# Widening the first 58 expert up-projection slabs, with a ScalarE copy, a GpSimd add and a later Gelu in place of the direct Gelu from PSUM

A Trainium2 kernel in raw Bass, reviewed for correctness before it was run.

## The reference

~~~python
import math
import jax, jax.numpy as jnp
from jax import lax
import numpy as np
D_MODEL = 1024
BATCH = 1
SEQ = 256
DEPTH = 2
EPS = 1e-6
MIX_DIM = D_MODEL
CONV_DIM = MIX_DIM // 2
CONV_GROUPS = 8
CONV_K = 3
LSTM_HEADS = 4
LSTM_DIM = MIX_DIM - CONV_DIM
LSTM_DH = LSTM_DIM // LSTM_HEADS
CHUNK = 128
OFF_XIN = 0
OFF_B = OFF_XIN + CONV_DIM
OFF_C = OFF_B + CONV_DIM
OFF_Q = OFF_C + CONV_DIM
OFF_K = OFF_Q + LSTM_DIM
OFF_V = OFF_K + LSTM_DIM
OFF_O = OFF_V + LSTM_DIM
OFF_IF = OFF_O + LSTM_DIM
IN_COLS = OFF_IF + 2 * LSTM_HEADS
N_MEM = 256
X_HEADS = 4
X_DH = D_MODEL // X_HEADS
P_HEADS = 8
N_KEYS = 128
N_EXPERTS = N_KEYS * N_KEYS
P_QDIM = 256
P_HALF = P_QDIM // 2
TOPK = 16
PEER_BLOCK = 128
kernel_name = 'hybrid_conv_mlstm_peer_block'
def rms_norm(x, g):
    xf = x.astype(jnp.float32)
    y = xf * lax.rsqrt(jnp.mean(xf * xf, axis=-1, keepdims=True) + EPS)
    return (y * g.astype(jnp.float32)).astype(x.dtype)
def mlstm_chunkwise(q, k, v, i_pre, f_pre):
    B, S, H, DH = q.shape
    NC = S // CHUNK
    f32 = jnp.float32
    def to_chunks(a):
        return a.astype(f32).reshape(B, NC, CHUNK, H, DH).transpose(1, 0, 3, 2, 4)
    def gate_chunks(a):
        return a.astype(f32).reshape(B, NC, CHUNK, H).transpose(1, 0, 3, 2)
    qc = to_chunks(q)
    kc = to_chunks(k) * (DH ** -0.5)
    vc = to_chunks(v)
    ig = gate_chunks(i_pre)
    bcum = jnp.cumsum(jax.nn.log_sigmoid(gate_chunks(f_pre)), axis=-1)
    mask = jnp.tril(jnp.ones((CHUNK, CHUNK), dtype=bool))
    def step(carry, inp):
        C, n, m = carry
        q_, k_, v_, i_, b_ = inp
        D = b_[..., :, None] - b_[..., None, :] + i_[..., None, :]
        D = jnp.where(mask, D, -jnp.inf)
        inter = b_ + m[..., None]
        m_t = jnp.maximum(inter, jnp.max(D, axis=-1))
        Dw = jnp.exp(D - m_t[..., None])
        iw = jnp.exp(inter - m_t)
        s = jnp.einsum('bhtd,bhsd->bhts', q_, k_) * Dw
        num = jnp.einsum('bhts,bhsv->bhtv', s, v_) + iw[..., None] * jnp.einsum('bhvk,bhtk->bhtv', C, q_)
        den = jnp.sum(s, axis=-1) + iw * jnp.einsum('bhtk,bhk->bht', q_, n)
        h = num / jnp.maximum(jnp.abs(den), jnp.exp(-m_t))[..., None]
        bL = b_[..., -1]
        gsum = bL[..., None] - b_ + i_
        m_new = jnp.maximum(bL + m, jnp.max(gsum, axis=-1))
        wdec = jnp.exp(bL + m - m_new)
        ws = jnp.exp(gsum - m_new[..., None])
        C_new = wdec[..., None, None] * C + jnp.einsum('bhsv,bhsk->bhvk', v_ * ws[..., None], k_)
        n_new = wdec[..., None] * n + jnp.einsum('bhs,bhsk->bhk', ws, k_)
        return (C_new, n_new, m_new), h
    init = (jnp.zeros((B, H, DH, DH), f32), jnp.zeros((B, H, DH), f32), jnp.zeros((B, H), f32))
    _, hs = lax.scan(step, init, (qc, kc, vc, ig, bcum))
    return hs.transpose(1, 0, 3, 2, 4).reshape(B, S, H, DH)
def hybrid_mixer(h, w_in, b_if, conv_w, conv_b, g_head, w_out):
    B, S, _ = h.shape
    z = h @ w_in
    xin = z[..., OFF_XIN:OFF_B]
    bg = z[..., OFF_B:OFF_C]
    cg = z[..., OFF_C:OFF_Q]
    q = z[..., OFF_Q:OFF_K].reshape(B, S, LSTM_HEADS, LSTM_DH)
    k = z[..., OFF_K:OFF_V].reshape(B, S, LSTM_HEADS, LSTM_DH)
    v = z[..., OFF_V:OFF_O].reshape(B, S, LSTM_HEADS, LSTM_DH)
    o = jax.nn.sigmoid(z[..., OFF_O:OFF_IF])
    gates = z[..., OFF_IF:] + b_if
    i_pre = gates[..., :LSTM_HEADS]
    f_pre = gates[..., LSTM_HEADS:]
    u = cg * xin
    c = lax.conv_general_dilated(u, conv_w[:, None, :], window_strides=(1,), padding=[(CONV_K - 1, 0)],
                                 dimension_numbers=('NWC', 'WIO', 'NWC'), feature_group_count=CONV_DIM)
    y_conv = bg * (c + conv_b)
    ht = mlstm_chunkwise(q, k, v, i_pre, f_pre).reshape(B, S, LSTM_DIM)
    hl = (o.astype(jnp.float32) * ht).reshape(B, S, LSTM_HEADS, LSTM_DH)
    hl = hl * lax.rsqrt(jnp.mean(hl * hl, axis=-1, keepdims=True) + EPS)
    y_lstm = (hl.reshape(B, S, LSTM_DIM) * g_head.astype(jnp.float32)).astype(h.dtype)
    return jnp.concatenate([y_conv, y_lstm], axis=-1) @ w_out
def memory_cross_attention(h, memn, w_xq, w_xk, w_xv, w_xo):
    B, S, _ = h.shape
    q = (h @ w_xq).reshape(B, S, X_HEADS, X_DH)
    k = (memn @ w_xk).reshape(B, N_MEM, X_HEADS, X_DH)
    v = (memn @ w_xv).reshape(B, N_MEM, X_HEADS, X_DH)
    s = jnp.einsum('bshd,bmhd->bhsm', q, k).astype(jnp.float32) * (X_DH ** -0.5)
    p = jax.nn.softmax(s, axis=-1).astype(h.dtype)
    out = jnp.einsum('bhsm,bmhd->bshd', p, v).reshape(B, S, D_MODEL)
    return out @ w_xo
def peer_ffn(h, w_pq, sub_keys, u_experts, v_experts):
    B, S, D = h.shape
    blocks = h.reshape(-1, PEER_BLOCK, D)
    def block(xb):
        q = (xb @ w_pq).reshape(PEER_BLOCK, P_HEADS, 2, P_HALF)
        sc = jnp.einsum('thpc,hpkc->thpk', q, sub_keys)
        sv, si = lax.top_k(sc, TOPK)
        cand = (sv[..., 0, :, None] + sv[..., 1, None, :]).reshape(PEER_BLOCK, P_HEADS, TOPK * TOPK)
        cid = (si[..., 0, :, None] * N_KEYS + si[..., 1, None, :]).reshape(PEER_BLOCK, P_HEADS, TOPK * TOPK)
        fv, fi = lax.top_k(cand, TOPK)
        eid = jnp.take_along_axis(cid, fi, axis=-1)
        g = jax.nn.softmax(fv.astype(jnp.float32), axis=-1).astype(xb.dtype)
        ue = jnp.take(u_experts, eid, axis=0)
        ve = jnp.take(v_experts, eid, axis=0)
        a = jax.nn.gelu(jnp.einsum('thkd,td->thk', ue, xb), approximate=False)
        return jnp.einsum('thk,thkd->td', g * a, ve)
    return lax.map(block, blocks).reshape(B, S, D)
def setup_inputs(seed: int = 0) -> dict:
    key = jax.random.key(seed)
    ks = jax.random.split(key, 24)
    def nrm(k, shape, scale):
        return jax.random.normal(k, shape, jnp.float32) * scale
    x = nrm(ks[0], (BATCH, SEQ, D_MODEL), 1.0)
    mem = nrm(ks[1], (BATCH, N_MEM, D_MODEL), 1.0)
    g_mix = 1.0 + nrm(ks[2], (DEPTH, D_MODEL), 0.02)
    w_in = nrm(ks[3], (DEPTH, D_MODEL, IN_COLS), D_MODEL ** -0.5)
    b_i = nrm(ks[4], (DEPTH, LSTM_HEADS), 0.1)
    b_f = 3.0 + nrm(ks[5], (DEPTH, LSTM_HEADS), 0.1)
    b_if = jnp.concatenate([b_i, b_f], axis=-1)
    conv_w = nrm(ks[6], (DEPTH, CONV_K, CONV_DIM), CONV_K ** -0.5)
    conv_b = nrm(ks[7], (DEPTH, CONV_DIM), 0.02)
    g_head = 1.0 + nrm(ks[8], (DEPTH, LSTM_DIM), 0.02)
    w_out = nrm(ks[9], (DEPTH, MIX_DIM, D_MODEL), MIX_DIM ** -0.5)
    g_xattn = 1.0 + nrm(ks[10], (DEPTH, D_MODEL), 0.02)
    g_mem = 1.0 + nrm(ks[11], (DEPTH, D_MODEL), 0.02)
    w_xq = nrm(ks[12], (DEPTH, D_MODEL, D_MODEL), D_MODEL ** -0.5)
    w_xk = nrm(ks[13], (DEPTH, D_MODEL, D_MODEL), D_MODEL ** -0.5)
    w_xv = nrm(ks[14], (DEPTH, D_MODEL, D_MODEL), D_MODEL ** -0.5)
    w_xo = nrm(ks[15], (DEPTH, D_MODEL, D_MODEL), D_MODEL ** -0.5)
    g_ffn = 1.0 + nrm(ks[16], (DEPTH, D_MODEL), 0.02)
    w_pq = nrm(ks[17], (DEPTH, D_MODEL, P_HEADS * P_QDIM), D_MODEL ** -0.5)
    sub_keys = nrm(ks[18], (DEPTH, P_HEADS, 2, N_KEYS, P_HALF), P_HALF ** -0.5)
    u_experts = nrm(ks[19], (DEPTH, N_EXPERTS, D_MODEL), D_MODEL ** -0.5)
    v_experts = nrm(ks[20], (DEPTH, N_EXPERTS, D_MODEL), 0.25)
    g_final = 1.0 + nrm(ks[21], (D_MODEL,), 0.02)
    return {'x': x, 'mem': mem, 'g_mix': g_mix, 'w_in': w_in, 'b_if': b_if, 'conv_w': conv_w,
            'conv_b': conv_b, 'g_head': g_head, 'w_out': w_out, 'g_xattn': g_xattn, 'g_mem': g_mem,
            'w_xq': w_xq, 'w_xk': w_xk, 'w_xv': w_xv, 'w_xo': w_xo, 'g_ffn': g_ffn, 'w_pq': w_pq,
            'sub_keys': sub_keys, 'u_experts': u_experts, 'v_experts': v_experts, 'g_final': g_final}
def reference(x, mem, g_mix, w_in, b_if, conv_w, conv_b, g_head, w_out, g_xattn, g_mem,
              w_xq, w_xk, w_xv, w_xo, g_ffn, w_pq, sub_keys, u_experts, v_experts, g_final):
    for l in range(DEPTH):
        h = rms_norm(x, g_mix[l])
        x = x + hybrid_mixer(h, w_in[l], b_if[l], conv_w[l], conv_b[l], g_head[l], w_out[l])
        h = rms_norm(x, g_xattn[l])
        x = x + memory_cross_attention(h, rms_norm(mem, g_mem[l]), w_xq[l], w_xk[l], w_xv[l], w_xo[l])
        h = rms_norm(x, g_ffn[l])
        x = x + peer_ffn(h, w_pq[l], sub_keys[l], u_experts[l], v_experts[l])
    return rms_norm(x, g_final)
_drawn_inputs = setup_inputs
def setup_inputs(seed=0):
    import zlib
    import numpy as np
    out = dict(_drawn_inputs(seed))
    spreads = {}
    factors = {'g_xattn': 7.31, 'g_mem': 5.779, 'g_final': 7.542, 'g_ffn': 3.146}
    for name, (base, spread) in spreads.items():
        noise = np.random.default_rng([zlib.crc32(name.encode()), seed]).standard_normal(out[name].shape)
        drawn = base * np.exp(spread * noise) if base else spread * noise
        out[name] = __import__('jax').numpy.asarray(drawn.astype(out[name].dtype))
    for name, factor in factors.items():
        out[name] = (out[name] * factor).astype(out[name].dtype)
    return out
~~~

## The kernel before

This version passed the check below.

Parts that the change does not touch are left out, as marked.

~~~python
from contextlib import ExitStack
import concourse.bass as bass
from concourse import mybir
FP32 = mybir.dt.float32
F32R = mybir.dt.float32r
BF16 = mybir.dt.bfloat16
U32 = mybir.dt.uint32
ALU = mybir.AluOpType
ACT = mybir.ActivationFunctionType
AX = mybir.AxisListType
ds = bass.ds
P = 128
D = 1024
KB = D // P
T = 256
TB = T // P
NMEM = 256
DEPTH = 2
EPS = 1e-6
LH = 4
LSTM_SCALE = 128 ** -0.5
XH = 4
X_SCALE = 256 ** -0.5
PH = 8
SETS = 2 * PH
TOPK = 16
NKEYS = 128
LOWEST = -3.4028234663852886e38
IN_SLABS, K_SLABS, OUT_SLABS, Q_SLABS, XV_SLABS, XO_SLABS, PQ_SLABS = 28, 8, 8, 8, 8, 8, 16
U_SLABS = V_SLABS = 128
IN_AT = 0
K1_AT = IN_AT + IN_SLABS
OUT_AT = K1_AT + K_SLABS // 2
K2_AT = OUT_AT + OUT_SLABS
Q_AT = K2_AT + K_SLABS // 2
XV_AT = Q_AT + Q_SLABS
XO_AT = XV_AT + XV_SLABS
PQ_AT = XO_AT + XO_SLABS
U_AT = PQ_AT + PQ_SLABS
V_AT = U_AT + U_SLABS
SLABS = V_AT + V_SLABS
Z_Q, Z_K, Z_V, Z_O, Z_B, Z_U, Z_C = range(0, IN_SLABS, 4)
Z_ORDER = (12, 16, 20, 24, 0, 8, 4)
RING = 4
IN_EV, K_EV = 0, IN_SLABS
Q_EV = K_EV + K_SLABS
PQ_EV = Q_EV + Q_SLABS
U_EV = PQ_EV + PQ_SLABS
ACT_EVS = U_EV + U_SLABS
Q_HALF = IN_SLABS
PQ_HALF = Q_HALF + Q_SLABS
HALVES = PQ_HALF + PQ_SLABS
DVE_EVS = OUT_SLABS + XO_SLABS
G_MIX, G_MEM, G_XATTN, G_FFN = 0, 8, 16, 24
G_HEAD, CONV_W, CONV_B, B_IF, W_IF = 32, 36, 48, 52, 60
N_PARAM = W_IF + KB * 8
USE_MIX, USE_MEM, USE_Y, USE_XATTN, USE_AO, USE_FFN, USES = range(7)
XN_INDEX = {USE_MIX: 0, USE_MEM: 1, USE_Y: 2, USE_XATTN: 3, USE_FFN: 4}
XN_USES = len(XN_INDEX)
PRE_MIX, PRE_FFN = 0, 1
X_PARTS = 4
SUM_MIX, SUM_MEM, SUM_OUT, SUM_XO, SUMS = 0, 3, 6, 12, 18
CHUNKED = 2 * KB
NORM_MIX, NORM_MEM, NORM_XATTN, NORM_FFN, NORMS = range(5)
WHOLE = 2
GROUPS = T // 4
HOT_AT = 60
RET_AT = 58
EXP_AT = 48
TAIL_AT = HOT_AT + GROUPS
WIDE_AT = HOT_AT - 2
WIDE = TAIL_AT - WIDE_AT
EARLY = RING - 1
H_SLOTS = 2
PARTS = 3
TEMPS = 88
LO_EVERY = 1.9
CAND = ((0, 2, 16), (2, 6, 8), (8, 8, 1))
N_CAND = sum(na * nb for _, na, nb in CAND)
# ... lines 80 to 94 left out
def trunk(nc, x, mem, slabs, params, sub_keys, out):
    ctx = ExitStack()
    with ctx:
        base = (nc.sbuf_base + 63) // 64 * 64
        limit = nc.sbuf_usable_end
        ctx.enter_context(nc.sbuf_tensor("arena", [P, (limit - base - 64) // 4], FP32))
        top = [base]
        def at(name, offset, shape, dt=FP32):
            return nc.alloc_sbuf_tensor_at(name, shape, dt, offset=offset)
        def sb(name, shape, dt=FP32):
# ... lines 105 to 109 left out
            assert top[0] <= limit, name
            return t
        raw = sb("raw", [P, RING, D])
        w_hi = sb("w_hi", [P, RING, KB, P], F32R)
        w_lo = sb("w_lo", [P, RING, KB, P], F32R)
        x_at = top[0]
        xT = sb("xT", [P, KB, T])
        act_at = top[0]
        act_2 = sb("act_2", [P, 2, KB, T], F32R)
        act_hi, act_lo = act_2[:, 0], act_2[:, 1]
        y_nat = [at(f"y_nat{b}", act_at + (2 * b + 1) * RING * T * 4, [P, 2, 512]) for b in range(TB)]
        h_in = at("h_in", act_at + RING * T * 4, [P, RING, T])
        hot_col = at("hot_col", x_at, [P, 2, P, 2], BF16)
        hot_row = at("hot_row", x_at + 2048, [P, 2, PARTS, P, 2], BF16)
        h_out = at("h_out", x_at + 6144, [P, H_SLOTS, T])
        early_hi = at("early_hi", x_at, [P, EARLY, T], F32R)
        early_in = at("early_in", x_at + EARLY * T * 4, [P, EARLY, T])
        early_lo = at("early_lo", x_at + EARLY * T * 4, [P, EARLY, T], F32R)
        ident = sb("ident", [P, P])
        eps = sb("eps", [P, 1])
        warm = sb("warm", [P, 1])
        ones = sb("ones", [P, P])
        tri = sb("tri", [P, P])
        iota = at("iota", top[0], [P, P, 2], BF16)
        top[0] += P * 2 * 2
        par_at = top[0]
        par = sb("par", [P, N_PARAM])
        wif_hi = sb("wif_hi", [P, KB, 8], F32R)
        wif_lo = sb("wif_lo", [P, KB, 8], F32R)
        row_is = at("row_is", par_at, [P, 2, P, 2], BF16)
        assert top[0] - par_at >= 4 * P * 2
# ... lines 141 to 219 left out
        h_park = nc.dram_tensor("h_park", (NKEYS, P, T), FP32, kind="Internal").ap()
        x_park = nc.dram_tensor("x_park", (P, KB, T), FP32, kind="Internal").ap()
        ps = ctx.enter_context(nc.psum_tensor("ps", [P, 8, 512], FP32))
        def pair(b0, n):
            return ps[:, b0:b0 + n // 2, :].rearrange("p b (i t) -> p (b i) t", i=2)
        def sem(name):
            return ctx.enter_context(nc.semaphore(name))
        raw_loaded = [sem(f"raw_loaded{j}") for j in range(RING)]
        lo_ready = [sem(f"lo_ready{j}") for j in range(RING)]
        h_stored = [sem(f"h_stored{j}") for j in range(H_SLOTS)]
        h_loaded = [sem(f"h_loaded{j}") for j in range(RING)]
        x_parked, x_back = sem("x_parked"), sem("x_back")
        hi_ready, slab_done = sem("hi_ready"), sem("slab_done")
        act_evac, dve_evac = sem("act_evac"), sem("dve_evac")
        half_out, u_half, u_sum = sem("half_out"), sem("u_half"), sem("u_sum")
        x_loaded = [sem(f"x_loaded{m}") for m in range(X_PARTS)]
        x_ffn, par_first, par_loaded = sem("x_ffn"), sem("par_first"), sem("par_loaded")
        mem_loaded, keys_loaded, out_stored = sem("mem_loaded"), sem("keys_loaded"), sem("out_stored")
        consts, const_step, pool_step = sem("consts"), sem("const_step"), sem("pool_step")
        sq_ready, ms_ready, xn_ready = sem("sq_ready"), sem("ms_ready"), sem("xn_ready")
        root_ready, hroot_ready, d2_ready = sem("root_ready"), sem("hroot_ready"), sem("d2_ready")
        act_hi_ready, act_ready = sem("act_hi_ready"), sem("act_ready")
        wif_hi_ready, wif_ready, gates_mm = sem("wif_hi_ready"), sem("wif_ready"), sem("gates_mm")
        g_row_ready, gates_tr = sem("g_row_ready"), sem("gates_tr")
        nf_ready, lnf_ready, ls_ready = sem("nf_ready"), sem("lnf_ready"), sem("ls_ready")
        cum_ready, r_ready, rows_mm = sem("cum_ready"), sem("r_ready"), sem("rows_mm")
        eb_ready, e_ready, bc_mm, pre_hi_ready = sem("eb_ready"), sem("e_ready"), sem("bc_mm"), sem("pre_hi_ready")
        pre_ready, scaled, y_done, summed = sem("pre_ready"), sem("scaled"), sem("y_done"), sem("summed")
        v2_ready, diag_ready, hr_mm = sem("v2_ready"), sem("diag_ready"), sem("hr_mm")
        v_tr, v_nat_ready = sem("v_tr"), sem("v_nat_ready")
        vmem_mm, vmem_act, vmem_dve, sq_chunk = sem("vmem_mm"), sem("vmem_act"), sem("vmem_dve"), sem("sq_chunk")
# ... lines 251 to 270 left out
        def _(sp):
            def load(j, slab):
                sp.dma_start(raw[:, j, :], slab).then_inc(raw_loaded[j], 16)
            sp.dma_start(par[:], params[0]).then_inc(par_first, 16)
            load(0, slabs[0])
# ... lines 276 to 283 left out
            def store_h(layer, g, j, n):
                sp.wait_ge(act_evac, layer * ACT_EVS + U_EV + RING + g * RING + (n + 1))
                settle(sp)
                sp.dma_start(h_park[ds(g * RING + n, 1)].rearrange("o p t -> (o p) t"),
                             h_out[:, j % H_SLOTS, :]).then_inc(h_stored[j % H_SLOTS], 16)
            def load_h(row, j):
                sp.dma_start(h_in[:, j, :], h_park[row].rearrange("o p t -> (o p) t")).then_inc(h_loaded[j], 16)
            for layer in range(DEPTH):
# ... lines 292 to 308 left out
                for j in range(RING):
                    next_slab(layer, U_AT, last, j)
                    store_h(layer, last, (j - H_SLOTS) % RING, j - H_SLOTS)
                    if j == 0:
                        sp.wait_ge(gate_mm, (layer + 1) * GROUPS + 1)
                        settle(sp)
                        for s in range(H_SLOTS):
                            sp.wait_ge(h_stored[s], layer * (U_SLABS // H_SLOTS * 16) + RING // H_SLOTS * 16 + 16)
                            settle(sp)
                        for n in range(EARLY):
# ... lines 319 to 321 left out
                for s in range(H_SLOTS):
                    sp.wait_ge(h_stored[s], (layer + 1) * (U_SLABS // H_SLOTS * 16) + 16)
                    settle(sp)
                sp.wait_ge(slab_done, layer * SLABS + V_AT)
                settle(sp)
                load_h(ds(EARLY, 1), EARLY)
# ... lines 328 to 335 left out
                load_h(ds(RING + EARLY, 1), EARLY)
                sp.wait_ge(slab_done, layer * SLABS + V_AT + EARLY)
                settle(sp)
                sp.dma_start(xT[:], x_park).then_inc(x_back, 16)
# ... lines 340 to 353 left out
        def _(pool):
            nc.gpsimd.memset(ident[:], 0.0).then_inc(const_step, 1)
            nc.gpsimd.memset(ones[:], 1.0).then_inc(const_step, 1)
            nc.gpsimd.memset(eps[:], EPS).then_inc(consts, 1)
            pool.wait_ge(const_step, 2)
            nc.gpsimd.affine_select(out=ident[:], in_=ident[:], compare_op=ALU.not_equal, fill=1.0,
                                    base=0, pattern=[[-1, P]], channel_multiplier=1).then_inc(consts, 1)
            nc.gpsimd.affine_select(out=tri[:], in_=ones[:], compare_op=ALU.is_ge, fill=0.0,
                                    base=0, pattern=[[1, P]], channel_multiplier=-1).then_inc(consts, 1)
            nc.gpsimd.iota(iota[:], [[1, P], [0, 2]], base=0, channel_multiplier=0,
                           allow_small_or_imprecise_dtypes=True).then_inc(consts, 1)
            def scale(dst, count, evacs, xns):
                pool.wait_ge(xn_ready, xns)
                pool.wait_ge(act_evac, evacs)
                for i in range(count):
                    last = nc.gpsimd.tensor_tensor(dst[:, i, :], dst[:, i, :], rstd_pre[:], ALU.mult)
                last.then_inc(scaled, 1)
            def sum_halves(layer, at0, squares):
                pool.wait_ge(sq_ready, layer * WHOLE + squares)
                for i, n in enumerate((4, 2, 1)):
                    if i:
                        pool.wait_ge(summed, layer * SUMS + at0 + i)
                    dst = sq_sum[:].unsqueeze(1) if n == 1 else sq[:, 0:n, :]
                    nc.gpsimd.tensor_tensor(dst, sq[:, 0:n, :], sq[:, n:2 * n, :], ALU.add).then_inc(summed, 1)
            def sum_chunks(layer, at0, chunks):
                for n in range(1, KB - 1):
                    pool.wait_ge(sq_chunk, layer * CHUNKED + chunks + n + 1)
                    if n > 1:
                        pool.wait_ge(summed, layer * SUMS + at0 + n - 1)
                    nc.gpsimd.tensor_tensor(sq_sum[:], sq[:, 0, :] if n == 1 else sq_sum[:], sq[:, n, :],
                                            ALU.add).then_inc(summed, 1)
            for layer in range(DEPTH):
                sum_halves(layer, SUM_MIX, 1)
                pool.wait_ge(slab_done, layer * SLABS + 2)
                pool.dma_start(memT[:], mem).then_inc(mem_loaded, 16)
                sum_halves(layer, SUM_MEM, 2)
                scale(zT, 2 * RING, layer * ACT_EVS + 2 * RING + RING, layer * (2 * XN_USES) + 2 * XN_INDEX[USE_MIX] + 1)
                sum_chunks(layer, SUM_OUT, 0)
                pool.wait_ge(slab_done, layer * SLABS + XO_AT)
                pool.dma_start(skT[:], sub_keys[ds(layer, 1)].rearrange("o p s k -> (o p) s k")).then_inc(keys_loaded, 16)
                sum_chunks(layer, SUM_XO, OUT_SLABS)
                scale(qpT, 2 * RING, layer * ACT_EVS + PQ_EV + 2 * RING + RING, layer * (2 * XN_USES) + 2 * XN_INDEX[USE_FFN] + 1)
                pool.wait_ge(act_ready, (layer + 1) * (2 * USES))
                settle(pool)
                pool.wait_ge(hot_row_ready, (layer + 1) * GROUPS + 1)
                settle(pool)
                pool.dma_start(par[:], params[ds(layer + 1, 1)].rearrange("o p f -> (o p) f")).then_inc(par_loaded, 16)
                pool.wait_ge(gate_copied, (layer + 1) * GROUPS + RING)
                settle(pool)
                def gated(g, j, h, n):
                    pool.wait_ge(h_loaded[j], (layer * (V_SLABS // RING) + g) * 16 + 16)
                    settle(pool)
                    nc.gpsimd.tensor_tensor(h[:, n:n + 1, :], h[:, n:n + 1, :], gate[:, ds(g * RING + j, 1), :],
                                            ALU.mult).then_inc(gated_ready, 1)
                for j in range(EARLY):
                    gated(0, j, early_in, j)
                gated(0, EARLY, h_in, EARLY)
                with pool.Fori(1, V_SLABS // RING) as g:
                    for j in range(RING):
                        gated(g, j, h_in, j)
                if layer < DEPTH - 1:
                    for j in (1, 3):
                        pool.wait_ge(hi_ready, (layer + 1) * SLABS + j + 1)
                        nc.gpsimd.tensor_tensor(w_lo[:, j].rearrange("p k c -> p (k c)"), raw[:, j, :],
                                                w_hi[:, j].rearrange("p k c -> p (k c)").bitcast(FP32),
                                                ALU.subtract).then_inc(lo_ready[j], 1)
        @block.scalar
        def _(act):
            step = Steps(act, act_step)
            def turn(layer, at0, g, j, evac):
                act.wait_ge(slab_done, layer * SLABS + at0 + g * RING + j + 1)
                if evac is not None:
                    evac(j, g * RING + j).then_inc(half_out, 1)
                act.wait_ge(raw_loaded[j], (layer * (SLABS // RING) + (at0 // RING + 2) + g) * 16)
                nc.scalar.activation(w_hi[:, j].rearrange("p k c -> p (k c)"), raw[:, j, :],
                                     ACT.Copy).then_inc(hi_ready, 1)
            def group(layer, at0, evac=None, slots=range(RING)):
                for j in slots:
                    turn(layer, at0, 0, j, evac)
# ... lines 433 to 455 left out
            def operand_hi(layer, use, free_at=None, dst=act_hi, order=(0, 1)):
                if free_at is not None:
                    act.wait_ge(slab_done, layer * SLABS + free_at)
                for i, half in enumerate(order):
                    act.wait_ge(xn_ready, layer * (2 * XN_USES) + 2 * XN_INDEX[use] + i + 1)
                    nc.scalar.activation(dst[:, 4 * half:4 * half + 4], xn[:, 4 * half:4 * half + 4],
                                         ACT.Copy).then_inc(act_hi_ready, 1)
            act.wait_ge(consts, 4)
            nc.scalar.sem_inc(act_evac, RING)
# ... lines 465 to 467 left out
            def first_hi(j):
                act.wait_ge(raw_loaded[j], 16)
                nc.scalar.activation(w_hi[:, j].rearrange("p k c -> p (k c)"), raw[:, j, :],
                                     ACT.Copy).then_inc(hi_ready, 1)
            def scaled_copies_next():
                nc.scalar.activation(warm[:], eps[:], ACT.Copy, scale=eps[:])
            scaled_copies_next()
            first_hi(0)
            for layer in range(DEPTH):
# ... lines 477 to 487 left out
                nc.scalar.activation(wif_hi[:].rearrange("p k c -> p (k c)"), par[:, W_IF:W_IF + KB * 8],
                                     ACT.Copy).then_inc(wif_hi_ready, 1)
                group(layer, Z_Q, copy_to(zT, Z_Q), (0, 1, 2))
                roots(layer * NORMS + NORM_MIX + 1, rstd_pre)
# ... lines 492 to 510 left out
                nc.scalar.activation(v_nat[:].rearrange("p b h c -> p (b h c)"),
                                     ps[:, 4:6, :].rearrange("p b c -> p (b c)"), ACT.Copy).then_inc(v_nat_ready, 1)
                act.wait_ge(act_evac, layer * ACT_EVS + Z_O + 4 + RING)
                nc.scalar.activation(o_sig[:], zT[:, Z_O:Z_O + 4, :], ACT.Sigmoid).then_inc(o_ready, 1)
                group(layer, Z_B, copy_to(zT, Z_B))
# ... lines 516 to 542 left out
                act.wait_ge(pt_mm, layer + 1)
                nc.scalar.activation(probT[:, 1], pair(6, 4), ACT.Copy).then_inc(pt_act, 1)
                group(layer, XV_AT + RING, slots=(0, 1, 2))
                for half in range(2):
                    act.wait_ge(*((vmem_mm, layer + 1), (slab_done, layer * SLABS + XO_AT))[half])
                    nc.scalar.activation(v_mem[:, 1, half * 512:half * 512 + 512], ps[:, 2 + half, :],
                                         ACT.Copy).then_inc(vmem_act, 1)
                group(layer, XV_AT + RING, slots=(3,))
                for half in range(2):
                    act.wait_ge(xo_mm, layer * 2 + half + 1)
                    nc.scalar.activation(act_hi[:, 4 * half:4 * half + 4], pair(4 + 2 * half, 4),
                                         ACT.Copy).then_inc(act_hi_ready, 1)
                x_group(layer, XO_AT, OUT_SLABS, G_FFN)
                roots(layer * NORMS + NORM_FFN + 1, rstd_pre)
                group(layer, PQ_AT, copy_to(qpT))
                operand_hi(layer, USE_FFN, PQ_AT)
                section(layer, PQ_AT + RING, PQ_SLABS - RING, copy_to(qpT, RING))
                def gelu_out(at0, g, j):
                    act.wait_ge(slab_done, layer * SLABS + U_AT + at0 + g * RING + j + 1)
                    act.wait_ge(h_stored[j % H_SLOTS], (layer * (U_SLABS // H_SLOTS) + at0 // 2 + g * 2 + j // 2) * 16 + 16)
                    nc.scalar.activation(h_out[:, j % H_SLOTS:j % H_SLOTS + 1, :], ps[:, j:j + 1, 0:T],
                                         ACT.Gelu).then_inc(act_evac, 1)
                    act.wait_ge(raw_loaded[j], (layer * (SLABS // RING) + ((U_AT + at0) // RING + 2) + g) * 16)
                    nc.scalar.activation(w_hi[:, j].rearrange("p k c -> p (k c)"), raw[:, j, :],
                                         ACT.Copy).then_inc(hi_ready, 1)
                def experts(at0, slabs_n):
                    with act.Fori(0, slabs_n // RING) as g:
                        for j in range(RING):
                            gelu_out(at0, g, j)
                def scores_out(b, dst):
                    act.wait_ge(sc_mm, layer * TB + b + 1)
                    nc.scalar.activation(dst[:].rearrange("p n k -> p (n k)"),
                                         ps[:, 4:8, :].rearrange("p b c -> p (b c)"), ACT.Copy).then_inc(sc_evac, 1)
                scores_out(0, scores0)
                act.wait_ge(x_parked, layer * 16 + 16)
                settle(act)
                act.wait_ge(act_evac, layer * ACT_EVS + U_EV + RING)
                settle(act)
                experts(0, RING)
                scores_out(1, scores1)
                experts(RING, EXP_AT - RING)
                act.wait_ge(fin_ready, layer + 1)
                nc.scalar.activation(g_exp[:], g_exp[:], ACT.Exp).then_inc(gexp_ready, 1)
                experts(EXP_AT, HOT_AT - RING - EXP_AT)
                def half_of(at0, g, j):
                    act.wait_ge(slab_done, layer * SLABS + U_AT + at0 + g * RING + j + 1)
                    act.wait_ge(h_stored[j % H_SLOTS], (layer * (U_SLABS // H_SLOTS) + at0 // 2 + g * 2 + j // 2) * 16 + 16)
                    nc.scalar.activation(h_out[:, j % H_SLOTS:j % H_SLOTS + 1, :], ps[:, j:j + 1, T:2 * T],
                                         ACT.Copy).then_inc(u_half, 1)
                    act.wait_ge(raw_loaded[j], (layer * (SLABS // RING) + ((U_AT + at0) // RING + 2) + g) * 16)
                    nc.scalar.activation(w_hi[:, j].rearrange("p k c -> p (k c)"), raw[:, j, :],
                                         ACT.Copy).then_inc(hi_ready, 1)
                def gelu_of(at0, g, j):
                    slot = h_out[:, j % H_SLOTS:j % H_SLOTS + 1, :]
                    act.wait_ge(u_sum, layer * WIDE + at0 - WIDE_AT + g * RING + j + 1)
                    nc.scalar.activation(slot, slot, ACT.Gelu).then_inc(act_evac, 1)
                for j in range(RING - 2):
                    gelu_out(HOT_AT - RING, 0, j)
                half_of(HOT_AT - RING, 0, RING - 2)
                gelu_of(HOT_AT - RING, 0, RING - 2)
                with act.Fori(0, GROUPS // RING) as g:
                    for s in range(RING):
                        half_of(HOT_AT - (0 if s else RING), g, (s - 1) % RING)
                        act.wait_ge(gate_mm, layer * GROUPS + g * RING + s + 2)
                        settle(act)
                        nc.scalar.activation(gate[:, :, ds(g * (4 * RING) + 4 * s, 4)],
                                             ps[:, 4 + s, :].rearrange("p (t i) -> p i t", t=4),
                                             ACT.Copy).then_inc(gate_copied, 1)
                        gelu_of(HOT_AT - (0 if s else RING), g, (s - 1) % RING)
                half_of(TAIL_AT - RING, 0, RING - 1)
                gelu_of(TAIL_AT - RING, 0, RING - 1)
                def gated_hi(g, j, hi=act_hi, h=h_in):
                    act.wait_ge(gated_ready, layer * V_SLABS + g * RING + j + 1)
                    nc.scalar.activation(hi[:, j:j + 1, :], h[:, j:j + 1, :], ACT.Copy).then_inc(ga_hi_ready, 1)
                for j in range(RING):
                    gelu_out(TAIL_AT, 0, j)
# ... lines 619 to 622 left out
                with act.Fori(0, V_SLABS // RING - 1) as g:
                    for j in range(RING):
                        act.wait_ge(slab_done, layer * SLABS + V_AT + g * RING + j + 1)
                        act.wait_ge(raw_loaded[j], (layer * (SLABS // RING) + (V_AT // RING + 2) + g) * 16)
                        nc.scalar.activation(w_hi[:, j].rearrange("p k c -> p (k c)"), raw[:, j, :],
                                             ACT.Copy).then_inc(hi_ready, 1)
                        gated_hi(g + 1, j)
                def next_layers(j):
                    act.wait_ge(slab_done, layer * SLABS + SLABS - RING + j + 1)
                    act.wait_ge(raw_loaded[j], (layer + 1) * (SLABS // RING * 16) + 16)
                    nc.scalar.activation(w_hi[:, j].rearrange("p k c -> p (k c)"), raw[:, j, :],
                                         ACT.Copy).then_inc(hi_ready, 1)
                last = layer == DEPTH - 1
                def y_out(half):
                    if half == 0:
                        act.wait_ge(y_done, layer * 3 + 2)
                    else:
                        act.wait_ge(slab_done, layer * SLABS + SLABS)
                    nc.scalar.activation(y_nat[1][:, half, :], ps[:, 2 + half, :], ACT.Copy).then_inc(y_act_ready, 1)
                def of_x(m):
                    act.wait_ge(x_ffn, layer * X_PARTS + m + 1)
# ... lines 644 to 668 left out
        def _(dve):
            step = Steps(dve, dve_step)
            def lo_part(layer, at0, g, j):
                dve.wait_ge(hi_ready, layer * SLABS + at0 + g * RING + j + 1)
                nc.vector.tensor_tensor(w_lo[:, j].rearrange("p k c -> p (k c)"), raw[:, j, :],
                                        w_hi[:, j].rearrange("p k c -> p (k c)").bitcast(FP32),
                                        ALU.subtract).then_inc(lo_ready[j], 1)
            def add_half(layer, dst, j, n, half):
                dve.wait_ge(half_out, layer * HALVES + half + n + 1)
                nc.vector.tensor_tensor(dst[:, ds(n, 1), :], dst[:, ds(n, 1), :], ps[:, j:j + 1, 0:T],
                                        ALU.add).then_inc(act_evac, 1)
            def z_group(layer, at0, slots=range(RING)):
                for j in slots:
# ... lines 682 to 751 left out
            for layer in range(DEPTH):
# ... lines 753 to 965 left out
                dve.wait_ge(gexp_ready, layer + 1)
                step.link(nc.vector.tensor_reduce(g_sum[:], g_exp[:], AX.X, ALU.add))
                step.link(nc.vector.reciprocal(g_sum[:], g_sum[:]))
                nc.vector.tensor_tensor(g_exp[:], g_exp[:], g_sum[:].unsqueeze(2).to_broadcast([P, TB * PH, TOPK]),
                                        ALU.mult).then_inc(decoded, 1)
                while due[0] < HOT_AT:
                    next_lo()
                dve.wait_ge(ret_mm, layer + 1)
                step.mark(nc.vector.tensor_copy(pick_at[:].rearrange("p i n e -> p (i n e)"), ps[:, 4, :]))
                g_pairs = ps[:, 5, 0:T].rearrange("p (n e) -> p n e", e=2)
                step.link(nc.vector.tensor_copy(g_parts[:, :, 0, :], g_pairs))
                step.link(nc.vector.tensor_tensor(g_rest[:], g_pairs, g_parts[:, :, 0, :], ALU.subtract))
                step.link(nc.vector.tensor_copy(g_parts[:, :, 1, :], g_rest[:]))
                step.link(nc.vector.tensor_tensor(g_parts[:, :, 2, :], g_rest[:], g_parts[:, :, 1, :], ALU.subtract))
                dve.wait_ge(x_parked, layer * 16 + 16)
                for j in range(2):
                    lo_part(layer, U_AT + HOT_AT, 0, j)
                def hot_rows(n):
                    dve.wait_ge(hot_row_ready, layer * GROUPS + n + 1)
                    settle(dve)
                    nc.vector.tensor_tensor(row_is[:], iota[:].unsqueeze(1).to_broadcast([P, 2, P, 2]),
                                            pick_at[:, 0, ds(n * 2, 2), :].unsqueeze(2).to_broadcast([P, 2, P, 2]),
                                            ALU.is_equal).then_inc(row_is_ready, 1)
                    dve.wait_ge(gate_mm, layer * GROUPS + n + 1)
                    dve.wait_ge(row_is_ready, layer * GROUPS + n + 1)
                    settle(dve)
                    nc.vector.tensor_tensor(hot_col[:], iota[:].unsqueeze(1).to_broadcast([P, 2, P, 2]),
                                            pick_at[:, 1, ds(n * 2, 2), :].unsqueeze(2).to_broadcast([P, 2, P, 2]),
                                            ALU.is_equal).then_inc(hot_col_ready, 1)
                    of_pick = g_parts[:, ds(n * 2, 2)].rearrange("p n i e -> p (n i) e")
                    for e in range(2):
# ... lines 997 to 999 left out
                    last.then_inc(hot_row_ready, 1)
                def add_u(n, j):
                    slot = h_out[:, j % H_SLOTS:j % H_SLOTS + 1, :]
                    dve.wait_ge(u_half, layer * WIDE + n + (HOT_AT - WIDE_AT + j + 1))
                    nc.vector.tensor_tensor(slot, slot, ps[:, j % RING:j % RING + 1, 0:T], ALU.add).then_inc(u_sum, 1)
                with dve.Fori(0, GROUPS // RING) as g:
                    for j in range(RING):
# ... lines 1007 to 1031 left out
                def y_to_x(m):
                    nc.vector.tensor_tensor(xT[:, 2 * m:2 * m + 2, :], xT[:, 2 * m:2 * m + 2, :],
                                            pair(4, 8)[:, 2 * m:2 * m + 2, :], ALU.add).then_inc(x_ffn, 1)
                def x_scaled(k):
                    if not last:
# ... lines 1037 to 1073 left out
        def _(pe):
# ... lines 1075 to 1141 left out
            for layer in range(DEPTH):
# ... lines 1143 to 1284 left out
                def xs_product(b, h):
# ... lines 1286 to 1288 left out
                    return last
                pe.wait_ge(act_evac, layer * ACT_EVS + PQ_EV + RING - 2)
                for b in range(TB):
                    for h in range(XH - 1):
                        xs_product(b, h)
                pe.wait_ge(act_evac, layer * ACT_EVS + PQ_EV + RING)
                for b in range(TB):
                    xs_product(b, XH - 1).then_inc(xs_mm, 1)
                def memory_values(n):
                    pe.wait_ge(lo_ready[n % RING], lo_count(layer, XV_AT, n // RING))
                    for half in range(2):
# ... lines 1300 to 1304 left out
                        if n == KB - 1 and half == 0:
                            last.then_inc(vmem_mm, 1)
                    last.then_inc(slab_done, 1)
                for n in range(4):
                    memory_values(n)
# ... lines 1310 to 1328 left out
                for half in range(2):
                    for n in range(2):
# ... lines 1331 to 1338 left out
                        if half == 1:
                            last.then_inc(slab_done, 1)
                x_group(layer, XO_AT, OUT_SLABS, first=2)
                def pre_chunk(k):
# ... lines 1343 to 1345 left out
                wide_group(layer, PQ_AT, PQ_EV, pre_2, before=pre_chunk, x_at=OUT_SLABS)
                wide_group(layer, PQ_AT + RING, PQ_EV + RING, pre_2)
                operand(layer, USE_FFN)
                project(layer, PQ_AT + 2 * RING, PQ_SLABS - 2 * RING, act_evac, PQ_EV + 2 * RING, ACT_EVS, True)
                pe.wait_ge(act_evac, layer * ACT_EVS + U_EV + RING - 1)
                pe.wait_ge(keys_loaded, layer * 16 + 16)
                pe.wait_ge(scaled, layer * 2 + 2)
                def scores(b):
                    for n in range(SETS):
                        if b == 0 and n == SETS - 1:
                            pe.wait_ge(act_evac, layer * ACT_EVS + U_EV + RING)
                        last = nc.tensor.matmul(ps[:, 4 + n // 4, (n % 4) * P:(n % 4 + 1) * P],
                                                qpT[:, n, b * P:(b + 1) * P], skT[:, n, :], start=True, stop=True)
                    last.then_inc(sc_mm, 1)
                scores(0)
                project(layer, U_AT, RING, act_evac, U_EV, ACT_EVS)
                pe.wait_ge(sc_evac, layer * TB + 1)
                scores(1)
                project(layer, U_AT + RING, RET_AT // RING * RING - RING, act_evac, U_EV + RING, ACT_EVS)
                at = RET_AT // RING * RING
                group(layer, U_AT + at, U_EV + at, slots=range(RET_AT % RING))
                pe.wait_ge(decoded, layer + 1)
                for i, src in enumerate((row_f[:], col_f[:], g_exp[:].rearrange("p c k -> p (c k)"))):
                    for b in range(TB):
                        last = nc.tensor.transpose(ps[:, 4 + i // 2, (i % 2) * T + b * P:(i % 2) * T + (b + 1) * P],
                                                   src[:, b * P:(b + 1) * P], ident[:])
                last.then_inc(ret_mm, 1)
                wide_group(layer, U_AT + at, U_EV + at, slots=range(RET_AT % RING, RING))
                def gates_of(n, s):
                    pe.wait_ge(gate_copied, layer * GROUPS + n + 1)
                    pe.wait_ge(hot_col_ready, layer * GROUPS + n + 1)
                    pe.wait_ge(hot_row_ready, layer * GROUPS + n + 2)
                    for i in range(4):
                        for part in range(PARTS):
                            last = nc.tensor.matmul(ps[:, 4 + s, i * P:(i + 1) * P], hot_col[:, i // 2, :, i % 2],
                                                    hot_row[:, i // 2, part, :, i % 2], start=(part == 0), stop=(part == PARTS - 1))
                    last.then_inc(gate_mm, 1)
                with pe.Fori(0, GROUPS // RING) as g:
                    for j in range(RING):
                        gates_of(g * RING + j, j)
                        pe.wait_ge(lo_ready[j], lo_count(layer, U_AT + HOT_AT, g))
                        pe.wait_ge(act_evac, layer * ACT_EVS + (U_EV + HOT_AT) + g * RING + j + 1)
                        wide_product(j, act_2)
                group(layer, U_AT + TAIL_AT, U_EV + TAIL_AT)
                def expert_out(g, j, first=False, final=False, hi=act_hi, lo=act_lo):
                    pe.wait_ge(lo_ready[j], lo_count(layer, V_AT, g))
                    pe.wait_ge(ga_ready, layer * V_SLABS + g * RING + j + 1)
                    for half in range(2):
                        for b in range(TB):
                            if first:
                                pe.wait_ge(act_evac, layer * ACT_EVS + U_EV + RING + TAIL_AT + 2 * b + half + 1)
                            for i, (w, a) in enumerate(((w_hi, hi), (w_lo, hi), (w_hi, lo))):
                                last = nc.tensor.matmul(ps[:, 2 * b + half, :], a[:, j, b * P:(b + 1) * P],
                                                        w[:, j, 4 * half:4 * half + 4, :].rearrange("p k c -> p (k c)"),
                                                        start=(first and i == 0), stop=(final and i == 2))
                            if final and half + b < 2:
                                last.then_inc(y_done, 1)
                    last.then_inc(slab_done, 1)
                for j in range(EARLY):
                    expert_out(0, j, first=(j == 0), hi=early_hi, lo=early_lo)
# ... lines 1406 to 1410 left out
                for half in range(2):
                    for j in range(RING):
# ... lines 1413 to 1422 left out
                        if half == 1:
                            last.then_inc(slab_done, 1)
                            if j == 1:
                                y_to_columns(layer, 0)
# ... lines 1427 to 1431 left out
def kernel(x, mem, g_mix, w_in, b_if, conv_w, conv_b, g_head, w_out, g_xattn, g_mem,
# ... lines 1433 to 1466 left out
    args = [nc.dram_tensor(name, a.shape, FP32, kind="ExternalInput").ap() for name, a in arrays.items()]
    out = nc.dram_tensor("out", (P, KB, T), FP32, kind="ExternalOutput").ap()
# ... lines 1469 to 1472 left out
~~~

## The change

The first 58 of each layer's 128 U slabs used the narrow product, with three passes accumulating into one 256-column half of a PSUM bank. They now use the wide form already used by PQ and the hot slabs: `w_hi` runs once over `act_2`, giving 512 columns, and `w_lo` adds into the first half. ScalarE copies both halves to a two-slot SBUF buffer `u_both`, the otherwise idle GpSimd adds them, and ScalarE applies Gelu one slab later into `h_out`. The buffer reuses parked `xT` space, so VectorE waits for the last of these Gelus before it builds the one-hot tiles there.

~~~diff
--- before.py
+++ after.py
@@ -121,8 +121,9 @@
         h_in = at("h_in", act_at + RING * T * 4, [P, RING, T])
         hot_col = at("hot_col", x_at, [P, 2, P, 2], BF16)
         hot_row = at("hot_row", x_at + 2048, [P, 2, PARTS, P, 2], BF16)
         h_out = at("h_out", x_at + 6144, [P, H_SLOTS, T])
+        u_both = at("u_both", x_at, [P, H_SLOTS, 2, T])
         early_hi = at("early_hi", x_at, [P, EARLY, T], F32R)
         early_in = at("early_in", x_at + EARLY * T * 4, [P, EARLY, T])
         early_lo = at("early_lo", x_at + EARLY * T * 4, [P, EARLY, T], F32R)
         ident = sb("ident", [P, P])
@@ -231,8 +232,9 @@
         x_parked, x_back = sem("x_parked"), sem("x_back")
         hi_ready, slab_done = sem("hi_ready"), sem("slab_done")
         act_evac, dve_evac = sem("act_evac"), sem("dve_evac")
         half_out, u_half, u_sum = sem("half_out"), sem("u_half"), sem("u_sum")
+        u_copied, u_added = sem("u_copied"), sem("u_added")
         x_loaded = [sem(f"x_loaded{m}") for m in range(X_PARTS)]
         x_ffn, par_first, par_loaded = sem("x_ffn"), sem("par_first"), sem("par_loaded")
         mem_loaded, keys_loaded, out_stored = sem("mem_loaded"), sem("keys_loaded"), sem("out_stored")
         consts, const_step, pool_step = sem("consts"), sem("const_step"), sem("pool_step")
@@ -392,8 +394,17 @@
                 pool.wait_ge(slab_done, layer * SLABS + XO_AT)
                 pool.dma_start(skT[:], sub_keys[ds(layer, 1)].rearrange("o p s k -> (o p) s k")).then_inc(keys_loaded, 16)
                 sum_chunks(layer, SUM_XO, OUT_SLABS)
                 scale(qpT, 2 * RING, layer * ACT_EVS + PQ_EV + 2 * RING + RING, layer * (2 * XN_USES) + 2 * XN_INDEX[USE_FFN] + 1)
+                def add_u(g, j):
+                    both = u_both[:, j % H_SLOTS]
+                    pool.wait_ge(u_copied, layer * WIDE_AT + g * RING + j + 1)
+                    nc.gpsimd.tensor_tensor(both[:, 0, :], both[:, 0, :], both[:, 1, :], ALU.add).then_inc(u_added, 1)
+                with pool.Fori(0, WIDE_AT // RING) as g:
+                    for j in range(RING):
+                        add_u(g, j)
+                for j in range(WIDE_AT % RING):
+                    add_u(WIDE_AT // RING, j)
                 pool.wait_ge(act_ready, (layer + 1) * (2 * USES))
                 settle(pool)
                 pool.wait_ge(hot_row_ready, (layer + 1) * GROUPS + 1)
                 settle(pool)
@@ -564,12 +575,26 @@
                                          ACT.Gelu).then_inc(act_evac, 1)
                     act.wait_ge(raw_loaded[j], (layer * (SLABS // RING) + ((U_AT + at0) // RING + 2) + g) * 16)
                     nc.scalar.activation(w_hi[:, j].rearrange("p k c -> p (k c)"), raw[:, j, :],
                                          ACT.Copy).then_inc(hi_ready, 1)
+                def both_out(at0, g, j):
+                    act.wait_ge(slab_done, layer * SLABS + U_AT + at0 + g * RING + j + 1)
+                    act.wait_ge(act_evac, layer * ACT_EVS + U_EV + RING + at0 + g * RING + j - 1)
+                    nc.scalar.activation(u_both[:, j % H_SLOTS].rearrange("p i t -> p (i t)"), ps[:, j, :],
+                                         ACT.Copy).then_inc(u_copied, 1)
+                    act.wait_ge(raw_loaded[j], (layer * (SLABS // RING) + ((U_AT + at0) // RING + 2) + g) * 16)
+                    nc.scalar.activation(w_hi[:, j].rearrange("p k c -> p (k c)"), raw[:, j, :],
+                                         ACT.Copy).then_inc(hi_ready, 1)
+                def added_gelu(at0, g, j):
+                    act.wait_ge(u_added, layer * WIDE_AT + at0 + g * RING + (j + 1))
+                    act.wait_ge(h_stored[j % H_SLOTS], (layer * (U_SLABS // H_SLOTS) + at0 // 2 + g * 2 + j // 2) * 16 + 16)
+                    nc.scalar.activation(h_out[:, j % H_SLOTS, :], u_both[:, j % H_SLOTS, 0, :],
+                                         ACT.Gelu).then_inc(act_evac, 1)
                 def experts(at0, slabs_n):
                     with act.Fori(0, slabs_n // RING) as g:
                         for j in range(RING):
-                            gelu_out(at0, g, j)
+                            both_out(at0, g, j)
+                            added_gelu(at0, g, j - 1)
                 def scores_out(b, dst):
                     act.wait_ge(sc_mm, layer * TB + b + 1)
                     nc.scalar.activation(dst[:].rearrange("p n k -> p (n k)"),
                                          ps[:, 4:8, :].rearrange("p b c -> p (b c)"), ACT.Copy).then_inc(sc_evac, 1)
@@ -577,9 +602,12 @@
                 act.wait_ge(x_parked, layer * 16 + 16)
                 settle(act)
                 act.wait_ge(act_evac, layer * ACT_EVS + U_EV + RING)
                 settle(act)
-                experts(0, RING)
+                for j in range(RING):
+                    both_out(0, 0, j)
+                    if j:
+                        added_gelu(0, 0, j - 1)
                 scores_out(1, scores1)
                 experts(RING, EXP_AT - RING)
                 act.wait_ge(fin_ready, layer + 1)
                 nc.scalar.activation(g_exp[:], g_exp[:], ACT.Exp).then_inc(gexp_ready, 1)
@@ -596,9 +624,11 @@
                     slot = h_out[:, j % H_SLOTS:j % H_SLOTS + 1, :]
                     act.wait_ge(u_sum, layer * WIDE + at0 - WIDE_AT + g * RING + j + 1)
                     nc.scalar.activation(slot, slot, ACT.Gelu).then_inc(act_evac, 1)
                 for j in range(RING - 2):
-                    gelu_out(HOT_AT - RING, 0, j)
+                    both_out(HOT_AT - RING, 0, j)
+                    added_gelu(HOT_AT - RING, 0, j - 1)
+                added_gelu(HOT_AT - RING, 0, RING - 3)
                 half_of(HOT_AT - RING, 0, RING - 2)
                 gelu_of(HOT_AT - RING, 0, RING - 2)
                 with act.Fori(0, GROUPS // RING) as g:
                     for s in range(RING):
@@ -977,8 +1007,9 @@
                 step.link(nc.vector.tensor_tensor(g_rest[:], g_pairs, g_parts[:, :, 0, :], ALU.subtract))
                 step.link(nc.vector.tensor_copy(g_parts[:, :, 1, :], g_rest[:]))
                 step.link(nc.vector.tensor_tensor(g_parts[:, :, 2, :], g_rest[:], g_parts[:, :, 1, :], ALU.subtract))
                 dve.wait_ge(x_parked, layer * 16 + 16)
+                dve.wait_ge(act_evac, layer * ACT_EVS + U_EV + RING + WIDE_AT)
                 for j in range(2):
                     lo_part(layer, U_AT + HOT_AT, 0, j)
                 def hot_rows(n):
                     dve.wait_ge(hot_row_ready, layer * GROUPS + n + 1)
@@ -1357,14 +1388,14 @@
                         last = nc.tensor.matmul(ps[:, 4 + n // 4, (n % 4) * P:(n % 4 + 1) * P],
                                                 qpT[:, n, b * P:(b + 1) * P], skT[:, n, :], start=True, stop=True)
                     last.then_inc(sc_mm, 1)
                 scores(0)
-                project(layer, U_AT, RING, act_evac, U_EV, ACT_EVS)
+                project(layer, U_AT, RING, act_evac, U_EV, ACT_EVS, True)
                 pe.wait_ge(sc_evac, layer * TB + 1)
                 scores(1)
-                project(layer, U_AT + RING, RET_AT // RING * RING - RING, act_evac, U_EV + RING, ACT_EVS)
+                project(layer, U_AT + RING, RET_AT // RING * RING - RING, act_evac, U_EV + RING, ACT_EVS, True)
                 at = RET_AT // RING * RING
-                group(layer, U_AT + at, U_EV + at, slots=range(RET_AT % RING))
+                wide_group(layer, U_AT + at, U_EV + at, slots=range(RET_AT % RING))
                 pe.wait_ge(decoded, layer + 1)
                 for i, src in enumerate((row_f[:], col_f[:], g_exp[:].rearrange("p c k -> p (c k)"))):
                     for b in range(TB):
                         last = nc.tensor.transpose(ps[:, 4 + i // 2, (i % 2) * T + b * P:(i % 2) * T + (b + 1) * P],
~~~

## The check

The check is the build for the chip, then a run in the instruction-level simulator with its race detector on. The run must end, and the outputs must be finite and agree with the reference within bounds. The ways it can end:

A. it passes
B. a data race: two accesses to the same memory (SBUF, PSUM or DRAM) that nothing orders, a PSUM bank conflict among them
C. a semaphore race: a wait that different increments can meet, or an increment or clear that is not ordered with a wait and can change what the wait sees
D. deadlock or hang: instructions wait on each other for ever, whether the build finds the cycle, the simulator stops, or the run times out
E. NaN or inf turns up in an output or on the way
F. wrong values: finite, but they differ from the reference by more than the check allows
G. a read of memory that was never written or still holds another tile's data, or an access out of bounds
H. the build refuses the kernel: no space, an operand or instruction that the hardware rules do not allow, or a check of the builder such as low-precision accumulation
I. the chip stops the program with an error

## The review, before the run

Let n be a U slab and base = `layer * ACT_EVS + U_EV + RING`. The Gelu of slab n brings `act_evac` to base + n + 1.

**Space.** `u_both` takes 2·2·256·4 = 4096 bytes from `x_at`. `h_out` starts at 6144, so the two are disjoint. It overlaps `hot_col` (0–1024), `hot_row` (2048–5120), the early tiles and `xT` chunks 0–3.
- On entry, ScalarE has waited for `x_parked` and for `act_evac` at base. The second wait covers all of PQ, and so the reads of `xT` that fed it.
- On exit, the new `dve.wait_ge(act_evac, ... + WIDE_AT)` needs 58 Gelus. Each follows its own copy and add. The hot tiles are written only after it.
- The early tiles come after the hot ones.

**`u_both` slots.** Copy n raises `u_copied`. GpSimd waits for n+1, adds in place and raises `u_added`. The Gelu waits for n+1. Copy n+2 reuses the slot and waits for base + (n+2) − 1, which is Gelu n finished. So ScalarE's write after its own read, and GpSimd's repeated in-place update, both pass through semaphores. For n = 0 and 1 the thresholds are already met.

**Counts.**
- Copies: 4 + 44 + 8 + 2 = 58.
- Gelus: 3 + 44 + 8 + 2 + 1 = 58.
- GpSimd adds: 14·4 + 2 = 58. The layer stride is `WIDE_AT` = 58 for both new semaphores.
- At j = −1 with at0 = 4, g = 0, the slab is 3. `u_added` wants 4, the slot is −1 % 2 = 1, and `h_stored[1]` wants (2 − 1)·16 + 16 = 32, the same as the old value for slab 3. At at0 = 48 and 56 the formulas give slabs 47 and 55 correctly.

**PSUM.** The product fills banks 0–3, and `ps[:, j, :]` is one bank. PE reuses a bank after `act_evac` for n−4. That now comes from the Gelu, which follows the copy through GpSimd, so the PSUM read is ordered too. Scores and the return transposes stay in banks 4–7. The last PQ reads of the upper halves precede VectorE's add of the lower halves, which raises `act_evac`. PE switches to wide for slabs 0–3, 4–55 and 56–57, exactly those ScalarE reads as two halves. Slabs 58 and 59 were already wide, and the tail stays narrow with `gelu_out`.

**Deadlock.** Gelu n−2 now comes after the `w_hi` copy for slab n+3.
- The old `gelu_out(n)` needed the store of n−2 before making `w_hi` for n+4. So SP's turn n, which issues that store, can only depend on the lo part of n, load n+4 and Gelu n−2. Slab n+3 is thus loaded a turn before SP waits for Gelu n−2.
- PE's slab n needs Gelu n−4, which precedes copy n−2.
- `scores_out(1)` needs no Gelu of slab 3, and PE's `scores(1)` waits only on `sc_evac`.
- The Exp still follows `w_hi` 51, as before.

**The new VectorE wait** deserves the least trust. It stands before lo parts 60 and 61, so Gelu 57 must not need them. Gelu 57 needs slab 57, the load of slab 61 (released by lo 57), the store of 55 (SP turn 57) and GpSimd's add 57. `while due[0] < HOT_AT` has already issued lo parts through 59. No cycle closes. GpSimd has nothing else due in this stretch; its `par` load waits for the end of the hot rows anyway.

**Operands and numerics.** The copy is [128, 512] to [128, 512], the Gelu [128, 256] to [128, 256], all FP32. GpSimd touches only SBUF, as the Trainium skill's PSUM page requires. Both halves are written before they are read. The fp32 sum has the same three terms as before, and expert selection is not touched.

**Residual doubts.** An unseen tensor could also lie in the first 4 KiB of the `xT` space during top-k. VectorE's `x_parked` wait comes only after top-k, and `scores1` at 8 KiB cannot fit beside `h_out`, so this is unlikely. The hidden body of `project` could treat its last argument otherwise, but PQ already uses it with two-half evacuation. `+ j - 1` on a loop expression should build.

Chances: A 83%, B 6%, C 1%, D 4%, E 1%, F 2%, G 1%, H 2%, I 0%.

Forecast: A

## The result

The version passed the check. It also gave the right result on a Trainium2 chip.

## An earlier try

An earlier version of this change failed with a data race:

~~~text
RaceCondition: Single-core race (core 0)
WRITE(u_both_60) without proper synchronization with prior op READ(u_both_60) which is Activation instruction #218, but this WRITE is only synchronized with Activation instructions through #214.
Prior Instruction I-1700 : ACT Activation wait:S[h_stored0]>=16 out=[dt.float32@h_out_59_set:[[512, 128], [1, 256]]] in=[dt.float32@u_both_60_set:[[1024, 128], [1, 256]], 0, 1, 0] func=ActivationFunctionType.Gelu  update:S[act_evac]++1
Current Instruction I-1702 : ACT Activation wait:S[slab_done]>=87 out=[dt.float32@u_both_60_set:[[1024, 128], [1, 512]]] in=[dt.float32@ps_set+1024:[[4096, 128], [1, 512]], 0, 1, 0] func=ActivationFunctionType.Copy  update:S[u_copied]++1
~~~

From that version to this one:

~~~diff
--- before.py
+++ after.py
@@ -572,18 +572,19 @@
                     act.wait_ge(slab_done, layer * SLABS + U_AT + at0 + g * RING + j + 1)
                     act.wait_ge(h_stored[j % H_SLOTS], (layer * (U_SLABS // H_SLOTS) + at0 // 2 + g * 2 + j // 2) * 16 + 16)
                     nc.scalar.activation(h_out[:, j % H_SLOTS:j % H_SLOTS + 1, :], ps[:, j:j + 1, 0:T],
                                          ACT.Gelu).then_inc(act_evac, 1)
                     act.wait_ge(raw_loaded[j], (layer * (SLABS // RING) + ((U_AT + at0) // RING + 2) + g) * 16)
                     nc.scalar.activation(w_hi[:, j].rearrange("p k c -> p (k c)"), raw[:, j, :],
                                          ACT.Copy).then_inc(hi_ready, 1)
                 def both_out(at0, g, j):
                     act.wait_ge(slab_done, layer * SLABS + U_AT + at0 + g * RING + j + 1)
+                    act.wait_ge(act_evac, layer * ACT_EVS + U_EV + RING + at0 + g * RING + j - 1)
                     nc.scalar.activation(u_both[:, j % H_SLOTS].rearrange("p i t -> p (i t)"), ps[:, j, :],
                                          ACT.Copy).then_inc(u_copied, 1)
                     act.wait_ge(raw_loaded[j], (layer * (SLABS // RING) + ((U_AT + at0) // RING + 2) + g) * 16)
                     nc.scalar.activation(w_hi[:, j].rearrange("p k c -> p (k c)"), raw[:, j, :],
                                          ACT.Copy).then_inc(hi_ready, 1)
                 def added_gelu(at0, g, j):
                     act.wait_ge(u_added, layer * WIDE_AT + at0 + g * RING + (j + 1))
                     act.wait_ge(h_stored[j % H_SLOTS], (layer * (U_SLABS // H_SLOTS) + at0 // 2 + g * 2 + j // 2) * 16 + 16)
                     nc.scalar.activation(h_out[:, j % H_SLOTS, :], u_both[:, j % H_SLOTS, 0, :],
~~~

## Which parts matter

Each of these was run through the same check:

- the change without its part at lines 981 to 1366 (from `for j in range(2):`) of the kernel before: failed with a data race ("RaceCondition: Single-core race (core 0) / WRITE(hot_col_57) without proper synchronization with prior op READ(u_both_60) which is Activation instruction #388, but this WRITE is only synchronized with Activation instructions through #387. / Prior Instruction I-1916 : ACT Activation wait:S[h_stored0]>=464 out=[dt.float32@h_out_59_set:[[512, 128], [1, 256]]] in=[dt.float32@u_both_60_set:[[1024, 128], [1, 256]], 0, 1, 0] func=ActivationFunctionType.Gelu  update:S[act_evac]++1")

## Why

Let n be a U slab and base = `layer * ACT_EVS + U_EV + RING`, so Gelu n brings `act_evac` to base + n + 1.

**Reuse of a `u_both` slot.** This is the riskiest place. Slot n % 2 is written by copy n, summed in place by GpSimd, read by Gelu n and overwritten by copy n+2. Copy to add to Gelu is ordered by `u_copied` and `u_added`. The last step, Gelu n before copy n+2, has both instructions on ScalarE. Its order comes from `act.wait_ge(act_evac, layer * ACT_EVS + U_EV + RING + at0 + g * RING + j - 1)`. For copy n+2 that is base + n + 1, which is Gelu n finished.

The earlier try lacked only this wait, and it failed. Its Gelu waits for `S[h_stored0]>=16`, which is slab 0 of layer 0. Its copy waits for `S[slab_done]>=87`. `U_AT` is 84, so 87 means slab 2. Gelu 0 stands before copy 2 in ScalarE's program, and the detector still refused the pair. Program order on one engine did not count as order.

The constant is tight on both sides. With `- 2`, copy n+2 would wait only for Gelu n−1, and the race would return. Without the `- 1`, copy n would wait for Gelu n−1. In ScalarE's code copy n stands before that Gelu, so the engine would wait on itself. Neither was run.

**Leaving the borrowed space.** `u_both` and `hot_col` both start at `x_at`. `hot_col` takes 1024 bytes, exactly the half of slot 0 that a Gelu reads. The line that separates them is `dve.wait_ge(act_evac, layer * ACT_EVS + U_EV + RING + WIDE_AT)`, which means 58 Gelus.

The run without the part from line 981 to 1366 decides this. It raced between the `hot_col` write and a Gelu waiting for `S[h_stored0]>=464`. 464 = 28·16 + 16 gives slab 56 of layer 0. ScalarE's order there is copy 57, `w_hi` for slab 61, Gelu 56, Gelu 57. VectorE's `lo_part` for slab 61 waits for that `w_hi` copy, directly before Gelu 56. This fits "through #387" against a read at #388. The old link therefore stops one instruction short.

That part also holds the three PE edits, so the run does not test the wait alone. Nothing printed shows the PE edits putting an order between a Gelu and the hot tiles, so the race is put down to the wait.

**The wait closes no cycle.** It stands before lo parts 60 and 61. Gelu 57 needs slab 57, hence lo part 57, and `while due[0] < HOT_AT` has already issued lo parts through 59. The passing run ended.

**Counts.** Copies are 4 + 44 + 8 + 2 = 58. Gelus are 3 + 44 + 8 + 2 + 1 = 58. Adds are 14·4 + 2 = 58. The stride `layer * WIDE_AT` matches all of them. At j = −1 with at0 = 4, Python's −1 // 2 = −1 and −1 % 2 = 1 give slab 3 its old threshold, 32 on `h_stored[1]`.

**PE and ScalarE agree on the format.** PE is wide for slabs 0–3, 4–55 and 56–57, exactly the copied ones. Had 56 and 57 stayed on `group`, GpSimd would have added whatever the upper half of the bank held from slabs 52 and 53, and the sums would be finite but off by another slab's `w_hi`·`act_lo` term, whose size is not shown (not run). PE reuses a bank after Gelu n−4, which follows the PSUM copy through GpSimd.

**Not settled.** No run isolates the PE edits, the GpSimd thresholds or the `h_stored` arithmetic. For these the passing check and the counts are the evidence.

## On a chip

The version also gave the right result on a Trainium2 chip, which is one reported result. What it does not show is the cost: by the Trainium skill's SBUF page, a VectorE instruction with two SBUF inputs, such as `lo_part`, and a GpSimd instruction that reads SBUF, such as the new add, cannot overlap, the second to issue waiting for the first to finish, and nothing shown measures this.

## The review in hindsight

The forecast was right, and two steps decided it. The first was the slot count: "Copy n+2 reuses the slot and waits for base + (n+2) − 1, which is Gelu n finished." It traced this order to a semaphore even though both instructions sit on ScalarE, and the earlier try shows that without that wait the check fails with a race.

The second was "On exit, the new `dve.wait_ge(act_evac, ... + WIDE_AT)` needs 58 Gelus." The run without that part raced on `hot_col` against a Gelu of slab 56. The review also named this wait as the place that deserves the least trust, and closed the cycle question with `while due[0] < HOT_AT`.

One small gap: the review did not say how far VectorE's existing waits reach without the new line. The `hi_ready` wait for slab 61 stops just before Gelu 56, and that shows the wait is needed.

## What to carry to other kernels

When a buffer is refilled by the same engine that last read it, look for a semaphore wait between that read and the refill; the detector rejected program order alone on ScalarE. When a step is delayed by one trip, recheck every later user of its memory: a wait that is tied to a neighbouring instruction, such as the `w_hi` copy here, may now stop just before the delayed one. Work out the threshold for the last trip as well as the first, since the second race was on slab 56 of 58.
